# A change to a kernel

A Trainium2 kernel in raw Bass. Each change is traced through the code before it is run; then its result is given, and at the end why.

## The inputs

From the reference program:

~~~python
D_MODEL = 1024
BATCH = 1
SEQ = 128
DEPTH = 2
DEC_BATCH = 1
DEC_SEQ = 512
PAST_LEN = 128
GRID_W = 64
N_MIXERS = 2
N_CONV_LAYERS = (DEPTH + 1) // 2
N_SSD_LAYERS = DEPTH // 2
CONV_K = 31
SSM_INNER = 2 * D_MODEL
SSM_HEAD_DIM = 64
SSM_HEADS = SSM_INNER // SSM_HEAD_DIM
SSM_GROUPS = 4
HEADS_PER_GROUP = SSM_HEADS // SSM_GROUPS
D_STATE = 128
SSM_CONV_K = 5
SSM_CONV_DIM = SSM_INNER + 2 * SSM_GROUPS * D_STATE
SSM_IN_DIM = SSM_INNER + SSM_CONV_DIM + 2 * SSM_HEADS
SSD_CHUNK = 128
N_EXPERTS = 16
EXPERT_FF = D_MODEL
EC_CAPACITY_FACTOR = 2
ALPHA = (2 * DEPTH) ** 0.25
BETA = (8 * DEPTH) ** -0.25
LN_EPS = 1e-5
kernel_name = "hybrid_conv_ssd_ecmoe_diffusion_step"
~~~

The reference program's inputs, by name, type and shape:

~~~text
x_prompt: float32 [1, 128, 1024]
x_sample: float32 [1, 512, 1024]
state_ssd: float32 [1, 1, 2, 32, 64, 128]
c: float32 [1, 1024]
c_ctx: float32 [1024]
ada_w: float32 [2, 1024, 6144]
ada_b: float32 [2, 6144]
ln_mix_g: float32 [2, 1024]
ln_mix_b: float32 [2, 1024]
ln_ffn_g: float32 [2, 1024]
ln_ffn_b: float32 [2, 1024]
conv_pw1_w: float32 [1, 1024, 2048]
conv_pw1_b: float32 [1, 2048]
conv_dw_w: float32 [1, 31, 1024]
conv_dw_b: float32 [1, 1024]
conv_ln_g: float32 [1, 1024]
conv_ln_b: float32 [1, 1024]
conv_pw2_w: float32 [1, 1024, 1024]
conv_pw2_b: float32 [1, 1024]
ssd_in_w: float32 [1, 1024, 5184]
ssd_conv_w: float32 [1, 5, 3072]
ssd_conv_b: float32 [1, 3072]
ssd_dt_bias: float32 [1, 2, 32]
ssd_a_log: float32 [1, 2, 32]
ssd_d_skip: float32 [1, 32]
ssd_norm_w: float32 [1, 2048]
ssd_out_w: float32 [1, 2048, 1024]
router_w: float32 [2, 1024, 16]
moe_w_gate: float32 [2, 16, 1024, 1024]
moe_w_up: float32 [2, 16, 1024, 1024]
moe_w_down: float32 [2, 16, 1024, 1024]
~~~

## The kernel

This version passes the check below. Parts that the changes do not touch are left out, as marked.

~~~python
from contextlib import ExitStack
import numpy as np
import concourse.bass as bass
from concourse import mybir
F32 = mybir.dt.float32
F32R = mybir.dt.float32r
ALU = mybir.AluOpType
ACT = mybir.ActivationFunctionType
AX = mybir.AxisListType
P = 128
D = 1024
KC = D // P
NS = 4
NT = 5
TOK = NT * P
# ... lines 16 to 24 left out
EXPERTS = 16
# ... lines 26 to 29 left out
GC = 512
HEADS = 32
HG = 8
HD = 64
STAPS = 5
R = 3
UNIT = KC * 512
HALF = UNIT // 2
# ... lines 38 to 49 left out
U_SSD = U_MOE0 + 6 * EXPERTS
U_MOE1 = U_SSD + 4 * GROUPS
# ... lines 52 to 54 left out
for _name, _k in (("ada_b", 96), ("pw1_b", 16), ("dw_w", KC * TAPS), ("dw_b", KC), ("cln_g", KC), ("cln_b", KC),
                  ("sc_w", 24 * STAPS), ("sc_b", 24), ("norm_w", 16), ("cond", KC * 2)):
# ... lines 57 to 61 left out
def scan_tasks():
    back = [(1, c, 1, int(c > 0)) for c in range(NS - 1, -1, -1)] + [(1, NS, 0, 1)]
    fwd = [(0, c, 1, int(c < NS - 1)) for c in range(NS)] + [(0, NS, 0, 1)]
    out, last, noff, nst = [], [0, 0], 0, 0
    for task in (x for both in zip(back, fwd) for x in both):
        dr, _, off, stt = task
        out.append(task + (noff, nst, last[dr]))
# ... lines 69 to 79 left out
    def sync(self, but=0):
        self.eng.wait_ge(self.sem, self.off + self.n - but)
def build(nc, w_stream, x_in, params, consts, router, w_dt, ln_rows, pw2_b, ssd_rows, state_in, y_out, state_out):
    ctx = ExitStack()
    with ctx:
        def sb(name, shape):
            return ctx.enter_context(nc.sbuf_tensor(name, shape, F32))
# ... lines 87 to 93 stand in the diff
        par = sb("par", [P, NCOLS])
        mT = sb("mT", [P, DEPTH, 48, 2])
        csil = sb("csil", [P, KC, 2])
        gate_bc = sb("gate_bc", [P, 2, D])
        ln_gb = sb("ln_gb", [P, 2, D])
        wr = sb("wr", [P, DEPTH, KC, EXPERTS])
        st = sb("st", [P, NT, 2, 6])
        mv = sb("mv", [P, NT, 2])
        rst = sb("rst", [P, NT])
        nmean = sb("nmean", [P, 2, NT])
        tmp = sb("tmp", [P, 2, 512])
        SCR = 23472
        scr_at = (nc.sbuf_base + 31) // 32 * 32
        scr = sb("scr", [P, SCR])
        at = {"conv": 0, "moe": 0, "ssd": 0}
        def take(stage, *shape):
            n = int(np.prod(shape))
            o = at[stage]
            at[stage] = o + n
            assert at[stage] <= SCR, (stage, at[stage])
            v = scr[:, o:o + n]
            if len(shape) == 2:
                return v.rearrange("p (a b) -> p a b", b=shape[1])
            if len(shape) == 3:
                return v.rearrange("p (a b c) -> p a b c", b=shape[1], c=shape[2])
            return v
        def take_r(name, stage, *shape):
            o = (at[stage] + 7) // 8 * 8
            at[stage] = o + int(np.prod(shape))
            assert at[stage] <= SCR, (stage, at[stage])
            return nc.alloc_sbuf_tensor_at(name, [P, *shape], F32R, offset=scr_at + 4 * o)
        upad = take("conv", KC, ROWS, PITCH)
        v = take("conv", KC, TOK)
        sig = take("conv", KC, TOK)
        pconv = take("conv", 2, TOK)
        sq = take("conv", 2, TOK)
        rstd = take("conv", TOK)
        pwb = take("conv", D)
# ... lines 132 to 135 left out
        psel = take("moe", NS, 2, CAP_S)
# ... lines 137 to 140 left out
        mark = at["moe"]
        affT = take("moe", TOK)
        work = take("moe", TOK)
        pos = take("moe", TOK)
# ... lines 145 to 147 left out
        at["moe"] = mark
        out_s = [take_r(f"out_s_{n}", "moe", D) for n in "hl"]
        out_p = [take_r(f"out_p_{n}", "moe", D) for n in "hl"]
        PT = take_r("PT", "moe", SAMPLE)
        PT_p = take_r("PT_p", "moe", P)
        xin_h = take_r("xin_h", "moe", 2, KC, SLOTS)
        xin_l = take_r("xin_l", "moe", 2, KC, SLOTS)
        hidT_h = take_r("hidT_h", "moe", KC, SLOTS)
        hidT_l = take_r("hidT_l", "moe", KC, SLOTS)
        w_h = [take_r(f"w_h{i}", "moe", 4, 512) for i in range(NB)]
# ... lines 158 to 163 stand in the diff
        BT = take("ssd", TOK)
        CT = take("ssd", TOK)
        dt = take("ssd", NT, 64)
        da = take("ssd", NT, 64)
        Ex = take("ssd", NT, 192)
        wst = take("ssd", NT, 64)
        srow = take("ssd", 160)
# ... lines 171 to 181 stand in the diff
        at["ssd"] = mark
        aM = take("ssd", 4, 512)
        Em = take("ssd", 4, 512)
# ... lines 185 to 197 stand in the diff
        m_le, m_ge = cst[:, C_LE:C_LE + P], cst[:, C_GE:C_GE + P]
        m_gt, m_lt = cst[:, C_GT:C_GT + P], cst[:, C_LT:C_LT + P]
        ones, mean_w = cst[:, C_ONE:C_ONE + P], cst[:, C_MEAN:C_MEAN + P]
        iota = cst[:, C_IOTA:C_IOTA + CAP_S]
        def par_v(name, *shape):
# ... lines 203 to 206 left out
        pw1_b = par_v("pw1_b")
        dw_w = par_v("dw_w", TAPS)
        dw_b = par_v("dw_b")
        cln_g, cln_b = par_v("cln_g"), par_v("cln_b")
        sc_w, sc_b = par_v("sc_w", STAPS), par_v("sc_b")
# ... lines 212 to 218 stand in the diff
            logits_mm lg_ready exp_ready aff_ready aff_tr posm_ready pos_tr psel_ready acol_ready out_split gather_mm xin_ready
            high_ready low_dve low_pool xsplit gated gu_mm silu_ready hid_ready hidT_tr hidT_ready down_mm down_out pt_tr pt_ready comb_mm comb_added
            dtr_mm dt_a dt_b dt_c da_ready cum_mm ex_ready cproj_mm raw_ready cconv_ready xf_ready xtr_mm xs_a xs_v
            z_mm z_silu y_z rms_a rms_b y_normed ytr_mm yT_ready out_mm out_added cb_mm cbm_ready y_init
            aM_ready seg_mm exp_m m_ready xd_ready yd_mm yd_added xw_ready off_mm off_added st_mm prev_ready
# ... lines 224 to 237 left out
        def glu(c, eng, step, gated, n_gated):
            i = (c // 4) * 8 + 4 + c % 4
            step.eng.wait_ge(s["glu_a"], i + 1)
            step(eng.tensor_tensor(upad[:, c, 0:8, HALO:HALO + GRID_W], upad[:, c, 0:8, HALO:HALO + GRID_W],
                                   sig[:, c, 0:SAMPLE].rearrange("p (r w) -> p r w", w=GRID_W), ALU.mult))
            step(eng.tensor_tensor(upad[:, c, 8, HALO:PITCH], upad[:, c, 8, HALO:PITCH],
                                   sig[:, c, SAMPLE:SAMPLE + PITCH - HALO], ALU.mult))
            step.sync()
            eng.tensor_tensor(upad[:, c, 9, 0:PITCH - HALO], upad[:, c, 9, 0:PITCH - HALO],
                              sig[:, c, SAMPLE + GRID_W - HALO:TOK], ALU.mult).then_inc(gated, 1)
# ... lines 248 to 251 left out
        def _(sp):
            sp.dma_start(par[:, :], params).then_inc(s["par_loaded"], 16)
            for j in range(R):
                sp.dma_start(ring[j][:, :], w_stream[j]).then_inc(landed[j], 16)
                if j == 0:
                    sp.dma_start(cst[:, :], consts).then_inc(s["cst_loaded"], 16)
            sp.dma_start(X[:, :, :], x_in).then_inc(s["x_loaded"], 16)
            def used(u):
# ... lines 260 to 267 left out
                if U_SSD <= u < U_MOE1:
                    g, k = (u - U_SSD) // 4, (u - U_SSD) % 4
                    return ((s["cproj_mm"], 6 * g + 2), (s["cproj_mm"], 6 * g + 6), (s["z_mm"], NT * (g + 1)),
                            (s["out_mm"], 2 * NT * (g + 1)))[k]
# ... lines 272 to 279 left out
            def load(u, p=0):
# ... lines 281 to 283 left out
                sp.dma_start(ring[j][:, 0:w], w_stream[p * 12 + u, :, 0:w]).then_inc(landed[j], 16)
# ... lines 285 to 300 left out
        def _(pe):
            def unit_wait(u0, k, p=0):
                j = (u0 + k) % R
                pe.wait_ge(landed[j], 16 * ((u0 + k) // R + 1) + p * (16 * 12 // R))
                return ring[j][:, :].rearrange("p (k n) -> p k n", n=512)
            def ada(L, u0):
# ... lines 307 to 312 left out
                for u in range(12):
# ... lines 314 to 320 left out
                    if u:
                        if L == 0 and u == 1:
                            pe.wait_ge(s["cst_loaded"], 16)
# ... lines 324 to 328 left out
            def build_hT(b, behind=None):
                if b == 0:
                    pe.wait_ge(s["x_loaded"], 16)
# ... lines 332 to 378 left out
            for i, k in enumerate(CONV_ORDER[:5] + list(CONV_POOL) + CONV_ORDER[5:]):
                if k in CONV_ORDER:
                    pe.wait_ge(s["conv_ready"], CONV_ORDER.index(k) + 1)
                else:
                    pe.wait_ge(s["conv_pool"], CONV_POOL.index(k) + 1)
# ... lines 384 to 392 left out
            pe.wait_ge(s["pwb_loaded"], 16)
# ... lines 394 to 502 left out
            def moe(L, u0):
                b = 2 * L + 1
                pe.wait_ge(s["wr_loaded"], 16)
# ... lines 506 to 512 left out
                pe.wait_ge(s["lgT_ready"], L + 1)
# ... lines 514 to 516 left out
                ins.then_inc(s["logits_tr"], 1)
# ... lines 518 to 540 left out
            pe.wait_ge(s["ssdp_loaded"], 32)
# ... lines 542 to 573 left out
            for g in range(GROUPS):
# ... lines 575 to 578 left out
                pe.wait_ge(landed[j0], 16 * (u0 // R + 1))
# ... lines 580 to 628 left out
                def ydiag(i):
# ... lines 630 to 632 left out
                    pe.wait_ge(s["m_ready"], 2 * n + 2)
# ... lines 634 to 649 left out
                for i, (dr, c, off, stt, noff, nst, prev) in enumerate(scan_tasks()):
                    noff += 8 * g
                    nst += 8 * g
                    if off:
# ... lines 654 to 657 left out
                        pe.wait_ge(s["state_loaded"], 32 * (g + 1))
                        if prev:
                            pe.wait_ge(s["prev_ready"], 8 * g + prev)
                        pe.matmul(bank[4 + noff % 2][:, :], CT[:, c * P:(c + 1) * P], prevS[:, dr, :],
                                  start=True, stop=True).then_inc(s["off_mm"], 1)
                    if stt:
                        pe.wait_ge(s["xw_ready"], nst + 1)
                        if nst % 8 < 2:
                            pe.wait_ge(s["z_silu"], NT * g + 2 + nst % 8)
                        else:
                            pe.wait_ge(s["prev_ready"], nst - 1)
                        pe.matmul(bank[6 + nst % 2][:, :], Btok[:, c, :], xw[:, nst % 2, :], start=True, stop=True)\
                          .then_inc(s["st_mm"], 1)
                    if i < KC:
                        if i == 0:
                            pe.wait_ge(s["exp_m"], 20 * (g + 1))
                        z_part(g, 3, i, w_z)
                for k in range(KC):
# ... lines 676 to 704 stand in the diff
        def _(act):
            step = Steps(act, s["act_step"])
            A = nc.scalar.activation
            def ada(L):
                def bias_cols(u):
# ... lines 710 to 712 left out
                    for i in range(4):
                        c = 4 * u + i
                        A(mT[:, L, c, :], bank[6 + u % 2][:, 2 * i:2 * i + 2], ACT.Identity,
                          bias=ada_bT[:, 48 * L + c:48 * L + c + 1]).then_inc(s["mT_ready"], 1)
                for u in range(12):
# ... lines 718 to 720 left out
                    A(mrow[0:2, u % 2, :], bank[4 + u % 2][0:2, :], ACT.Copy).then_inc(s["mrow_ready"], 1)
# ... lines 722 to 724 left out
            def hT_evac(b):
                L, sh = b // 2, shift_part(b)
                act.wait_ge(s["mT_ready"], 48 * (L + 1))
                for k in range(KC):
                    act.wait_ge(s["hT_tr"], 8 * b + k + 1)
                    A(hT[:, k, 0:SAMPLE], bank[k % 2][:, :], ACT.Identity, bias=mT[:, L, sh + k, 0:1],
                      scale=mT[:, L, sh + 8 + k, 0:1]).then_inc(s["hTs_ready"], 1)
            def gate_evac(b, b0=4):
                for i in range(4):
                    act.wait_ge(s["gate_mm"], 4 * b + i + 1)
                    A(gate_bc[:, i // 2, (i % 2) * 512:(i % 2 + 1) * 512], bank[b0 + i][:, :], ACT.Copy)\
                        .then_inc(s["gate_ready"], 1)
            def normalise(b):
                for t in range(NT):
                    act.wait_ge(s["ln_stat"], NT * b + t + 1)
                    r = rst[:, t:t + 1]
                    step(A(r, r, ACT.Sqrt))
                    step.sync()
                    step(A(nmean[:, 1, t:t + 1], nmean[:, 0, t:t + 1], ACT.Copy, scale=r))
                    step.sync()
                    A(X[:, t, :], X[:, t, :], ACT.Identity, bias=nmean[:, 1, t:t + 1], scale=r)\
                        .then_inc(s["ln_normed"], 1)
            act.wait_ge(s["par_loaded"], 16)
            A(csil[:, :, :].rearrange("p a b -> p (a b)"), cond, ACT.Silu).then_inc(s["cond_ready"], 1)
# ... lines 749 to 752 left out
            for i in range(16):
# ... lines 754 to 756 left out
                if (i // 4) % 2 == 0:
                    bias = pw1_b[:, c:c + 1]
                    step(A(upad[:, c, 0:8, HALO:HALO + GRID_W], a[:, :].rearrange("p (r w) -> p r w", w=GRID_W),
                           ACT.Identity, bias=bias))
                    step(A(upad[:, c, 8, HALO:PITCH], b[:, 0:PITCH - HALO], ACT.Identity, bias=bias))
                    step.sync()
                    A(upad[:, c, 9, 0:PITCH - HALO], b[:, GRID_W - HALO:P], ACT.Identity, bias=bias).then_inc(s["glu_a"], 1)
                else:
# ... lines 765 to 767 left out
                    A(sig[:, c, SAMPLE:TOK], b[:, 0:P], ACT.Sigmoid, bias=bias).then_inc(s["glu_a"], 1)
            ada(1)
            for k in range(KC):
# ... lines 771 to 773 left out
                A(sq[:, k % 2, :], v[:, k, :], ACT.Square).then_inc(s["sq_ready"], 1)
            act.wait_ge(s["var_ready"], 2)
            A(rstd, rstd, ACT.Sqrt).then_inc(s["rstd_ready"], 1)
# ... lines 777 to 795 left out
            def high(L, u0, p, e, m):
# ... lines 797 to 799 left out
                act.wait_ge(landed[j], 16 * ((u0 + u) // R + 1) + p * (16 * 12 // R))
# ... lines 801 to 808 left out
                A(w_h[m % NB][:, :, :], src, ACT.Copy).then_inc(s["high_ready"], 1)
            def silu(L, p, e, h):
# ... lines 811 to 814 left out
                A(hid[0:SLOTS, h, :], bank[2 * h][0:SLOTS, :], ACT.Silu).then_inc(s["silu_ready"], 1)
            def down_evac(L, p, e, h):
# ... lines 817 to 820 left out
                A(bk[0:SLOTS, :], bk[0:SLOTS, :], ACT.Copy, scale=gcol[0:SLOTS, e:e + 1]).then_inc(s["gated"], 1)
                act.wait_ge(s["gated"], 2 * Ei + (h + 1))
                A(out_s[0][64 * e:64 * e + CAP_S, c], bk[0:CAP_S, :], ACT.Copy).then_inc(s["down_out"], 1)
                A(out_p[0][32 * e:32 * e + CAP_P, c], bk[CAP_S:SLOTS, :], ACT.Copy).then_inc(s["down_out"], 1)
            def pair(L, u0, p, last):
                Pi = 8 * L + p
                for e in range(2):
# ... lines 828 to 840 left out
                    if e == 0:
# ... lines 842 to 845 left out
                        A(gcol[0:SLOTS, :], bank[1][0:SLOTS, P:P + 2], ACT.Copy).then_inc(s["pt_ready"], 1)
                        A(PT[:, :], bank[0][:, :], ACT.Copy).then_inc(s["pt_ready"], 1)
                        A(PT_p[0:64, :], bank[1][0:64, 0:P], ACT.Copy).then_inc(s["pt_ready"], 1)
# ... lines 849 to 857 left out
            def moe(L, u0):
# ... lines 859 to 861 left out
                A(lg, lg, ACT.Exp).then_inc(s["exp_ready"], 1)
# ... lines 863 to 874 left out
            act.wait_ge(s["ssdp_loaded"], 32)
            A(srow[:, 64:128], srow[:, 64:128], ACT.Exp).then_inc(s["dt_b"], 1)
            act.wait_ge(s["dt_a"], 2)
            A(dtmp[:, 1, :], dtmp[:, 1, :], ACT.Exp).then_inc(s["dt_b"], 1)
            act.wait_ge(s["dt_a"], 3)
            A(dtmp[:, 2, :], dtmp[:, 2, :], ACT.Ln).then_inc(s["dt_b"], 1)
            def ssd_raw(g, j):
# ... lines 882 to 885 left out
                step(A(raw[:, i % 2, 2:2 + SAMPLE], bank[i % 2][:, :], ACT.Copy))
                step.sync()
                A(raw[:, i % 2, SAMPLE + 6:SAMPLE + 6 + P], bank[2 + i % 2][:, 0:P], ACT.Copy).then_inc(s["raw_ready"], 1)
            def ssd_silu(g, j):
# ... lines 890 to 894 left out
                A(dst, cv[:, i % 2, :], ACT.Silu).then_inc(s["xf_ready"], 1)
            def ssd_xs(g, j):
# ... lines 897 to 899 left out
                dst = Btok[:, 0:NS, :] if j == 0 else xs[:, 0:NS, (j - 2) * P:(j - 1) * P]
                A(dst, src, ACT.Copy).then_inc(s["xs_a"], 1)
            def z_silu(g, t):
                act.wait_ge(s["z_mm"], NT * g + t + 1)
                A(zt[t], bank[(0, 6, 7, 0, 1)[t]][:, :], ACT.Silu).then_inc(s["z_silu"], 1)
            def rms_sqrt(g, ts, n):
                act.wait_ge(s["rms_a"], 2 * g + n)
                A(rms[:, 1, ts], rms[:, 1, ts], ACT.Sqrt).then_inc(s["rms_b"], 1)
# ... lines 908 to 914 stand in the diff
                ssd_raw(g, 0)
                for j in range(6):
                    if j < 5:
                        ssd_raw(g, j + 1)
                    ssd_silu(g, j)
# ... lines 920 to 926 left out
                if g == 0:
                    for c in range(NT):
                        act.wait_ge(s["cum_mm"], NT)
                        o = 192 * (c % 2)
                        A(Ex[:, c, :], bank[(7, 7, 6, 6, 5)[c]][:, o:o + 192], ACT.Exp).then_inc(s["ex_ready"], 1)
                for i in range(2 * NT):
                    n = 10 * g + i
                    if n >= 2:
                        act.wait_ge(s["yd_mm"], n - 1)
                    for dr in range(2):
                        act.wait_ge(s["seg_mm"], 2 * n + dr + 1)
# ... lines 938 to 949 stand in the diff
        def _(pool):
            def moe_low(L, u0):
                with pool.Fori(0, EXPERTS) as E:
                    for m in POOL_LOW:
                        j = (u0 + m // 2) % R
                        pool.wait_ge(s["high_ready"], HALVES * (16 * L + E) + (m + 1))
                        src = ring[j][:, (m % 2) * HALF:(m % 2 + 1) * HALF].rearrange("p (k n) -> p k n", n=512)
                        nc.gpsimd.tensor_tensor(w_l[m % NB][:, :, :], src, w_h[m % NB][:, :, :].bitcast(F32),
                                                ALU.subtract).then_inc(s["low_pool"], 1)
            pool.dma_start(wr[:, :, :, :], router).then_inc(s["wr_loaded"], 16)
            pool.dma_start(pwb[0:1, :], pw2_b).then_inc(s["pwb_loaded"], 16)
            pool.dma_start(ln_gb[:, :, :], ln_rows[0:1].partition_broadcast(P)).then_inc(s["ln_loaded"], 16)
            nc.gpsimd.memset(upad.rearrange("p a b c -> p (a b c)"), 0.0).then_inc(s["upad_zero"], 1)
            pool_step = Steps(pool, s["pool_step"])
            for c in CONV_POOL:
                glu(c, nc.gpsimd, pool_step, s["glu_sig_pool"], CONV_POOL.index(c) + 1)
                out, rows = taps(c)
                pool_step(nc.gpsimd.tensor_scalar(out, rows(0), dw_w[:, c, 0:1], dw_b[:, c:c + 1], ALU.mult, ALU.add))
                for k in range(1, TAPS):
                    prod = pconv[:, k % 2, :].rearrange("p (r w) -> p r w", w=GRID_W)
                    pool_step(nc.gpsimd.tensor_scalar(prod, rows(k), dw_w[:, c, k:k + 1], None, ALU.mult))
                    pool_step.sync()
                    ins = nc.gpsimd.tensor_tensor(out, out, prod, ALU.add)
                    if k < TAPS - 1:
                        pool_step(ins)
                    else:
                        ins.then_inc(s["conv_pool"], 1)
            def ln_shift(b):
                pool.wait_ge(s["ln_loaded"], 16 * (b + 1))
# ... lines 979 to 982 left out
            for b in range(1, 4):
                pool.wait_ge(s["x_ready"], 5 * b)
                pool.wait_ge(s["ln_loaded"], 16 * b)
                pool.dma_start(ln_gb[:, :, :], ln_rows[b:b + 1].partition_broadcast(P)).then_inc(s["ln_loaded"], 16)
                if b != 2:
                    moe_low(b // 2, U_MOE0 if b == 1 else U_MOE1)
                    ln_shift(b)
                    continue
                pool.dma_start(srow, ssd_rows.partition_broadcast(P)).then_inc(s["ssdp_loaded"], 16)
# ... lines 992 to 998 stand in the diff
                            pool.wait_ge(s["off_mm"], 8 * g)
                            pool.wait_ge(s["st_out"], 32 * g)
                        pool.dma_start(prevS[:, dr, :], state_in[dr, :, g * GC:(g + 1) * GC]).then_inc(s["state_loaded"], 16)
                    pool.wait_ge(s["xs_a"], 5 * g + 5)
                    pool.wait_ge(s["xs_v"], 5 * g + 5)
                    def y_init():
                        skip = srow[:, 128 + HG * g:128 + HG * (g + 1)]
                        for t in range(NT):
                            nc.gpsimd.tensor_tensor(
                                Y[:, t, :].rearrange("p (h d) -> p h d", d=HD),
                                xs[:, t, :].rearrange("p (h d) -> p h d", d=HD),
                                skip.rearrange("p (h d) -> p h d", d=1).broadcast_to([P, HG, HD]),
                                ALU.mult).then_inc(s["y_init"], 1)
                    if g == 0:
                        pool.wait_ge(s["da_ready"], 1)
                    for i in range(2 * NT):
# ... lines 1015 to 1020 left out
                        for dr in range(2):
                            h0 = 32 * dr + HG * g + 4 * q
                            nc.gpsimd.tensor_tensor(
# ... lines 1024 to 1026 left out
                                ALU.mult).then_inc(s["aM_ready"], 1)
                    for k, (dr, c) in enumerate([x[:2] for x in scan_tasks() if x[3]]):
                        n = 8 * g + k
                        if n >= 2:
                            pool.wait_ge(s["st_mm"], n - 1)
                        if n == 0:
                            pool.wait_ge(s["dt_c"], 1)
                        h0 = 32 * dr + HG * g
                        nc.gpsimd.tensor_tensor(
# ... lines 1036 to 1041 stand in the diff
                ln_shift(2)
        @block.vector
        def _(dve):
            V = nc.vector
            step = Steps(dve, s["dve_step"])
            def link(ins):
                step(ins)
                step.sync()
            def hT_evac(b):
                L, sh = b // 2, shift_part(b)
                dve.wait_ge(s["mT_ready"], 48 * (L + 1))
                for k in range(KC):
                    dve.wait_ge(s["hT_tr"], 8 * b + k + 1)
                    V.tensor_scalar(hT[:, k, SAMPLE:TOK], bank[2 + k % 2][:, 0:P], mT[:, L, sh + 8 + k, 1:2],
                                    mT[:, L, sh + k, 1:2], ALU.mult, ALU.add).then_inc(s["hTp_ready"], 1)
            def residual(f, t, h, buf, out_sem=None):
                c = slice(h * 512, (h + 1) * 512)
                link(V.tensor_tensor(tmp[:, buf, :], f, gate_bc[:, int(t == NS), c], ALU.mult))
                ins = V.scalar_tensor_tensor(X[:, t, c], X[:, t, c], ALPHA, tmp[:, buf, :], ALU.mult, ALU.add)
# ... lines 1061 to 1064 left out
            def ln_stats(b, t):
# ... lines 1066 to 1070 left out
                step(V.tensor_scalar(nmean[:, 0, t:t + 1], mv[:, t, 0:1], -1.0, None, ALU.mult))
                link(V.tensor_scalar(rst[:, t:t + 1], mv[:, t, 1:2], EPS, None, ALU.add))
                V.reciprocal(rst[:, t:t + 1], rst[:, t:t + 1]).then_inc(s["ln_stat"], 1)
            def ln_scale(b, t):
                dve.wait_ge(s["ln_normed"], NT * b + t + 1)
                dve.wait_ge(s["ln_loaded"], 16 * (b + 1))
                V.tensor_tensor(X[:, t, :], X[:, t, :], ln_gb[:, 0, :], ALU.mult).then_inc(s["ln_scaled"], 1)
# ... lines 1078 to 1085 left out
            dve.wait_ge(s["par_loaded"], 16)
# ... lines 1087 to 1091 left out
            for chunks in CONV_DVE:
                for c in chunks:
                    glu(c, V, step, s["glu_sig"], CONV_ORDER.index(c) + 1)
                for k in range(TAPS):
                    for j, c in enumerate(chunks):
                        out, rows = taps(c)
                        if k == 0:
                            step(V.tensor_scalar(out, rows(0), dw_w[:, c, 0:1], dw_b[:, c:c + 1], ALU.mult, ALU.add))
                            continue
                        step.sync(len(chunks) - 1 - (j if k == TAPS - 1 else 0))
                        ins = V.scalar_tensor_tensor(out, rows(k), dw_w[:, c, k:k + 1], out, ALU.mult, ALU.add)
# ... lines 1103 to 1107 left out
            dve.wait_ge(s["conv_pool"], len(CONV_POOL))
            dve.wait_ge(s["mean_mm"], 1)
            for k in range(KC):
                step(V.tensor_tensor(v[:, k, 0:SAMPLE], v[:, k, 0:SAMPLE], bank[0][:, :], ALU.subtract))
                step.sync()
                V.tensor_tensor(v[:, k, SAMPLE:TOK], v[:, k, SAMPLE:TOK], bank[2][:, 0:P], ALU.subtract).then_inc(s["centered"], 1)
# ... lines 1114 to 1117 left out
            V.reciprocal(rstd[:, SAMPLE:TOK], rstd[:, SAMPLE:TOK]).then_inc(s["var_ready"], 1)
            dve.wait_ge(s["rstd_ready"], 1)
            dve.wait_ge(s["centered"], 8)
            for k in range(KC):
                V.tensor_tensor(v[:, k, :], v[:, k, :], rstd, ALU.mult).then_inc(s["normed"], 1)
# ... lines 1123 to 1175 left out
            def out_low(L, p, e, h):
# ... lines 1177 to 1181 left out
                V.tensor_tensor(out_s[1][64 * a:64 * a + CAP_S, c], bk[0:CAP_S, :],
                                out_s[0][64 * a:64 * a + CAP_S, c].bitcast(F32), ALU.subtract).then_inc(s["out_split"], 1)
                V.tensor_tensor(out_p[1][32 * a:32 * a + CAP_P, c], bk[CAP_S:SLOTS, :],
                                out_p[0][32 * a:32 * a + CAP_P, c].bitcast(F32), ALU.subtract).then_inc(s["out_split"], 1)
# ... lines 1186 to 1236 left out
            def moe(L, u0):
# ... lines 1238 to 1246 left out
                V.tensor_copy(work[0:EXPERTS, SAMPLE:TOK], bank[5][0:EXPERTS, 0:P]).then_inc(s["lgT_ready"], 1)
                dve.wait_ge(s["logits_tr"], L + 1)
# ... lines 1249 to 1252 left out
                V.tensor_tensor(lg, lgp, bc(small[:, 0, :]), ALU.subtract).then_inc(s["lg_ready"], 1)
# ... lines 1254 to 1256 left out
                V.tensor_tensor(aff, lg, bc(small[:, 2, :]), ALU.mult).then_inc(s["aff_ready"], 1)
# ... lines 1258 to 1270 left out
                V.tensor_tensor(pos[0:E, :], pos[0:E, :], work[0:E, :], ALU.mult).then_inc(s["posm_ready"], 1)
# ... lines 1272 to 1299 left out
            dve.wait_ge(s["ssdp_loaded"], 32)
# ... lines 1301 to 1324 left out
            V.scalar_tensor_tensor(da, dt, -1.0, arow, ALU.mult, ALU.mult).then_inc(s["da_ready"], 1)
# ... lines 1326 to 1349 left out
            for g in range(GROUPS):
                if g:
                    dve.wait_ge(s["out_mm"], 10 * g)
# ... lines 1353 to 1360 left out
                if g == 0:
                    dve.wait_ge(s["ex_ready"], 5)
                    V.tensor_tensor(wst, dt, Ex[:, :, 64:128], ALU.mult).then_inc(s["dt_c"], 1)
                dve.wait_ge(s["cb_mm"], g + 1)
                for dr in range(2):
# ... lines 1366 to 1370 left out
                    V.tensor_tensor(CBm[:, dr, SAMPLE:TOK], bank[5][:, 0:P], m, ALU.mult).then_inc(s["cbm_ready"], 1)
                dve.wait_ge(s["cbm_ready"], 4 * (g + 1))
                for i in range(2 * NT + 1):
                    if i < 2 * NT:
                        n = 10 * g + i
                        c, q = i // 2, i % 2
                        for dr in range(2):
# ... lines 1378 to 1381 left out
                            V.tensor_tensor(Xd[:, a, :].rearrange("p (h d) -> p h d", d=HD),
                                            xs[:, c, 256 * q:256 * (q + 1)].rearrange("p (h d) -> p h d", d=HD),
                                            dt[:, c, h0:h0 + 4].rearrange("p (h d) -> p h d", d=1).broadcast_to([P, 4, HD]),
                                            ALU.mult).then_inc(s["xd_ready"], 1)
                            dve.wait_ge(s["exp_m"], 2 * n + dr + 1)
                            V.tensor_tensor(Em[:, a, :].rearrange("p (h k) -> p h k", k=P),
                                            Em[:, a, :].rearrange("p (h k) -> p h k", k=P),
                                            CBm[:, dr, c * P:(c + 1) * P].rearrange("p (h k) -> p h k", h=1)
                                            .broadcast_to([P, 4, P]), ALU.mult).then_inc(s["m_ready"], 1)
                    if i:
# ... lines 1392 to 1395 left out
                        y = Y[:, c, 256 * q:256 * (q + 1)]
                        V.tensor_tensor(y, y, bank[4 + n % 2][:, 0:256], ALU.add).then_inc(s["yd_added"], 1)
                dve.wait_ge(s["yd_added"], 10 * (g + 1))
                dve.wait_ge(s["state_loaded"], 32 * (g + 1))
                for dr, c, off, stt, noff, nst, prev in scan_tasks():
# ... lines 1401 to 1405 left out
                    if prev:
                        dve.wait_ge(s["prev_ready"], 8 * g + prev)
                    if off:
# ... lines 1409 to 1412 left out
                        link(V.tensor_tensor(tm.rearrange("p (h d) -> p h d", d=HD),
                                             bank[4 + noff % 2][:, :].rearrange("p (h d) -> p h d", d=HD),
                                             bc(Ex[:, c, h0:h0 + HG]), ALU.mult))
                        V.tensor_tensor(Y[:, c, :], Y[:, c, :], tm, ALU.add).then_inc(s["off_added"], 1)
                    if stt:
                        pv = prevS[:, dr, :]
                        own = bank[6 + nst % 2][:, :]
                        dve.wait_ge(s["st_mm"], nst + 1)
                        if off:
                            link(V.tensor_tensor(pv.rearrange("p (h d) -> p h d", d=HD), pv.rearrange("p (h d) -> p h d", d=HD),
                                                 bc(Ex[:, c, 128 + h0:128 + h0 + HG]), ALU.mult))
                            V.tensor_tensor(pv, pv, own, ALU.add).then_inc(s["prev_ready"], 1)
                        else:
                            V.tensor_copy(pv, own).then_inc(s["prev_ready"], 1)
                dve.wait_ge(s["off_added"], 8 * (g + 1))
                def norm_y(t0, t1, n):
                    for t in range(t0, t1):
                        dve.wait_ge(s["z_silu"], NT * g + t + 1)
                        V.tensor_tensor(Y[:, t, :], Y[:, t, :], zt[t], ALU.mult).then_inc(s["y_z"], 1)
                    for t in range(t0, t1):
                        dve.wait_ge(s["y_z"], NT * g + t + 1)
                        link(V.tensor_tensor_reduce(out=tmp[:, t % 2, :], in0=Y[:, t, :], in1=Y[:, t, :], scale=1.0,
                                                    scalar=0.0, op0=ALU.mult, op1=ALU.add, accum_out=rms[:, 0, t:t + 1]))
                    link(V.tensor_scalar(rms[:, 1, t0:t1], rms[:, 0, t0:t1], 1.0 / GC, EPS, ALU.mult, ALU.add))
                    V.reciprocal(rms[:, 1, t0:t1], rms[:, 1, t0:t1]).then_inc(s["rms_a"], 1)
                    dve.wait_ge(s["rms_b"], 2 * g + n)
                    for t in range(t0, t1):
# ... lines 1440 to 1446 stand in the diff
                    dve.wait_ge(s["out_mm"], 10 * g + i + 1)
                    if g and i == 0:
                        dve.wait_ge(s["out_added"], 10 * g)
                    f = facc_s[:, t, h * 512:(h + 1) * 512]
                    V.tensor_tensor(f, f, bank[i % 8][:, :], ALU.add).then_inc(s["out_added"], 1)
# ... lines 1452 to 1456 left out
def kernel(**inputs):
# ... lines 1458 to 1466 left out
    units = np.empty((UNITS, P, UNIT), np.float32)
# ... lines 1468 to 1471 left out
    for L, u0 in ((0, U_MOE0), (1, U_MOE1)):
        v = units[u0:u0 + 6 * EXPERTS].reshape(EXPERTS, 6, P, UNIT)
# ... lines 1474 to 1478 left out
    for g in range(GROUPS):
        u = U_SSD + 4 * g
# ... lines 1481 to 1483 left out
        units[u, :, 0:UNIT // 2] = bc
        units[u, :, UNIT // 2:] = 0
        units[u + 1] = blocks(w_in[:, 2048 + g * GC:2048 + (g + 1) * GC])[0]
        units[u + 2] = blocks(w_in[:, g * GC:(g + 1) * GC])[0]
        units[u + 3] = w_out[g * GC:(g + 1) * GC].reshape(4, P, D).transpose(1, 0, 2).reshape(P, -1)
    x = np.concatenate([a["x_sample"].reshape(NS, P, D), a["x_prompt"].reshape(1, P, D)]).transpose(1, 0, 2)
    cols = {
# ... lines 1491 to 1494 left out
        "norm_w": feat(a["ssd_norm_w"][0]),
# ... lines 1496 to 1499 left out
    consts = np.concatenate([i == j, i <= j, i >= j, i > j, i < j, np.ones((P, P)), np.full((P, P), 1.0 / D),
# ... lines 1501 to 1512 left out
    for name, arr in feeds.items():
        arr = np.ascontiguousarray(arr)
        arrays[name] = arr
        args.append(nc.dram_tensor(name, arr.shape, mybir.dt.from_np(arr.dtype), kind="ExternalInput").ap())
    args.append(nc.dram_tensor("y_out", (P, NT, D), F32, kind="ExternalOutput").ap())
    args.append(nc.dram_tensor("state_out", (2, P, HEADS * HD), F32, kind="ExternalOutput").ap())
# ... lines 1519 to 1524 left out
~~~

## The check

Each version is built for the chip and then run in the instruction-level simulator with its race detector on. The run must end, and the outputs must be finite and agree with the reference within bounds. A version can fail by a data race, a semaphore race, a deadlock, NaN or inf, wrong values, a read of memory that it has not written, or a refusal by the build. The simulator fills memory that was never written with NaN and refuses most reads of bytes that still belong to an earlier tile. The race detector takes semaphore waits and drains, with what follows from them, as order. Queue order serves between TensorE's matmuls and transposes, except in the row-tile case below; on another engine it does not order a compute instruction's write after an earlier compute instruction's read, whatever the distance. It also counts as data races, when nothing orders them, two engines on one PSUM bank and 32-partition quadrant, reads included; two matmuls from different row tiles of one tiling mode into one bank and quadrant; and two Pool instructions in which different Q7 cores both read or both write the same 16 partitions, the cores being counted from each operand's start partition. A wait on an engine's compute instruction covers its earlier compute instructions. Most reads of SBUF or PSUM bytes last written under another tensor's name are refused, padding included.

## Change 1, to the kernel above

~~~diff
--- before.py
+++ after.py
@@ -87,7 +87,11 @@
         def sem(name):
             return ctx.enter_context(nc.semaphore(name))
         bank = [ctx.enter_context(nc.psum_tensor(f"bank{i}", [P, 512], F32)) for i in range(8)]
-        ring = [sb(f"ring{i}", [P, UNIT]) for i in range(R)]
+        ring, ring_low = [], []
+        for i in range(R):
+            slot_at = (nc.sbuf_base + 31) // 32 * 32
+            ring.append(sb(f"ring{i}", [P, UNIT]))
+            ring_low.append(nc.alloc_sbuf_tensor_at(f"ring_low{i}", [P, UNIT], F32R, offset=slot_at))
         X = sb("X", [P, NT, D])
         hT = sb("hT", [P, KC, TOK])
         cst = sb("cst", [P, NCONST])
@@ -158,6 +162,7 @@
         w_l = [take_r(f"w_l{i}", "moe", 4, 512) for i in range(NB)]
         facc_m = hT[:, :, :].rearrange("p a b -> p (a b)").rearrange("p (a b) -> p a b", b=D)
         facc_s = take("ssd", NT, D)
+        XS_AT = at["ssd"]
         xs = take("ssd", NT, GC)
         Y = take("ssd", NT, GC)
         Btok = take("ssd", NT, P)
@@ -171,11 +176,12 @@
         prevS = take("ssd", 2, GC)
         rms = take("ssd", 2, NT)
         mark = at["ssd"]
+        CB_AT = (mark + 7) // 8 * 8
         CBm = take("ssd", 2, NT * P)
         at["ssd"] = mark
         dtmp = take("ssd", 3, NT * 64)
         at["ssd"] = mark + 2 * NT * P
-        mark = at["ssd"]
+        mark = at["ssd"] = (at["ssd"] + 7) // 8 * 8
         raw = take("ssd", 2, SAMPLE + P + 8)
         cv = take("ssd", 2, TOK)
         xf = take("ssd", 2, TOK)
@@ -185,13 +191,21 @@
         end = at["ssd"]
         at["ssd"] = mark
         zt14 = take("ssd", 4, GC)
-        yT = take("ssd", 4, TOK)
+        yT_h = take_r("yT_h", "ssd", 4, TOK)
+        yT_l4 = take_r("yT_l4", "ssd", 4, P)
+        at["ssd"] = mark
+        yT_l = take_r("yT_l", "ssd", NS, 4, P)
         at["ssd"] = end
         Xd = take("ssd", 4, 256)
         at["ssd"] = end
         wdt = take("ssd", KC, 64)
         at["ssd"] = end + 4 * 256
+        after_xw = at["ssd"]
         xw = take("ssd", 2, GC)
+        wo_h = []
+        for at["ssd"] in (CB_AT, XS_AT, XS_AT + D, after_xw):
+            wo_h.append(take_r(f"wo_h{len(wo_h)}", "ssd", D))
+        at["ssd"] = after_xw + 2 * GC
         zt0 = take("ssd", GC)
         zt = [zt0] + [zt14[:, i, :] for i in range(4)]
         ident = cst[:, C_ID:C_ID + P]
@@ -212,7 +226,7 @@
         norm_w = par_v("norm_w")
         cond = par_v("cond")
         landed = [sem(f"slot_landed{i}") for i in range(R)]
-        names = """lgT_ready logits_tr pool_step glu_sig_pool conv_pool x_loaded par_loaded cst_loaded wr_loaded ln_loaded pwb_loaded ssdp_loaded state_loaded
+        names = """wo_high wo_low yT_low lgT_ready logits_tr pool_step glu_sig_pool conv_pool x_loaded par_loaded cst_loaded wr_loaded ln_loaded pwb_loaded ssdp_loaded state_loaded
             dve_step act_step adab_ready cond_ready ada_mm mrow_ready ada_tr mT_ready
             hT_tr hTs_ready hTp_ready gate_mm gate_ready upad_zero pw1_done glu_a glu_sig conv_ready mean_mm centered
             sq_ready var_mm var_ready rstd_ready normed v_ready f_mm f_added ln_stat ln_normed ln_scaled x_ready
@@ -676,29 +690,40 @@
                     z_part(g, 4, k, w_z)
                 j3 = (u0 + 3) % R
                 pe.wait_ge(landed[j3], 16 * ((u0 + 3) // R + 1))
-                w_o = ring[j3][:, :].rearrange("p (k n) -> p k n", n=D)
+                wo_l = ring_low[j3][:, :].rearrange("p (k n) -> p k n", n=D)
                 def turn_y(t):
                     n = NT * g + t
                     pe.wait_ge(s["y_normed"], n + 1)
-                    if t >= 2:
-                        pe.wait_ge(s["yT_ready"], 4 * (n - 1))
+                    if t == 2:
+                        pe.wait_ge(s["prev_ready"], 8 * (g + 1))
+                    if t == NS:
+                        pe.wait_ge(s["yT_low"], 4 * (NT * g + 1))
                     for i in range(4):
-                        ins = pe.transpose(bank[4 + t % 2][:, i * P:(i + 1) * P], Y[:, t, i * P:(i + 1) * P], ident)
+                        ins = pe.transpose(bank[4 + t % NS][:, i * P:(i + 1) * P], Y[:, t, i * P:(i + 1) * P], ident)
                     ins.then_inc(s["ytr_mm"], 1)
                 for t in range(NS):
                     turn_y(t)
+                pe.wait_ge(s["wo_high"], 4 * (g + 1))
                 pe.wait_ge(s["z_silu"], NT * (g + 1))
                 pe.wait_ge(s["prev_ready"], 8 * (g + 1))
                 for i in range(2 * NT):
                     t, h = i // 2, i % 2
                     if i == 4:
                         turn_y(NS)
-                    pe.wait_ge(s["yT_ready"], 4 * (NT * g + (NT if i >= 4 else t + 1)))
+                    pe.wait_ge(s["yT_low"], 4 * (NT * g + (NT if i >= 4 else t + 1)))
                     if i >= 8:
                         pe.wait_ge(s["out_added"], 10 * g + i - 7)
+                    n = slice(h * 512, (h + 1) * 512)
                     for k in range(4):
-                        ins = pe.matmul(bank[i % 8][:, :], yT[:, k, t * P:(t + 1) * P], w_o[:, k, h * 512:(h + 1) * 512],
-                                        start=(k == 0), stop=(k == 3))
+                        yh = yT_h[:, k, t * P:(t + 1) * P]
+                        yl = yT_l[:, t, k, :] if t < NS else yT_l4[:, k, :]
+                        pe.matmul(bank[i % 8][:, :], yh, wo_h[k][:, n], start=(k == 0), stop=False)
+                        pe.matmul(bank[i % 8][:, :], yl, wo_h[k][:, n], start=False, stop=False)
+                    for k in range(4):
+                        if i == 0:
+                            pe.wait_ge(s["wo_low"], 4 * g + k + 1)
+                        ins = pe.matmul(bank[i % 8][:, :], yT_h[:, k, t * P:(t + 1) * P], wo_l[:, k, n],
+                                        start=False, stop=(k == 3))
                     ins.then_inc(s["out_mm"], 1)
             moe(1, U_MOE1)
         @block.scalar
@@ -908,7 +933,7 @@
             def yT_evac(g, t):
                 act.wait_ge(s["ytr_mm"], NT * g + t + 1)
                 for i in range(4):
-                    A(yT[:, i, t * P:(t + 1) * P], bank[4 + t % 2][:, i * P:(i + 1) * P], ACT.Copy,
+                    A(yT_h[:, i, t * P:(t + 1) * P], bank[4 + t % NS][:, i * P:(i + 1) * P], ACT.Copy,
                       scale=norm_w[:, 4 * g + i:4 * g + i + 1]).then_inc(s["yT_ready"], 1)
             for g in range(GROUPS):
                 act.wait_ge(s["upad_zero"], g + 2)
@@ -938,12 +963,21 @@
                         A(Em[:, 2 * (n % 2) + dr, :], bank[2 * dr + n % 2][:, :], ACT.Exp).then_inc(s["exp_m"], 1)
                 for t in range(1, NS):
                     z_silu(g, t)
+                j3 = (U_SSD + 4 * g + 3) % R
+                act.wait_ge(landed[j3], 16 * ((U_SSD + 4 * g + 3) // R + 1))
+                act.wait_ge(s["m_ready"], 20 * (g + 1))
+                for k in range(4):
+                    if k == 1:
+                        act.wait_ge(s["xw_ready"], 8 * (g + 1))
+                    if k == 3:
+                        act.wait_ge(s["st_mm"], 8 * (g + 1))
+                    A(wo_h[k][:, :], ring[j3][:, k * D:(k + 1) * D], ACT.Copy).then_inc(s["wo_high"], 1)
                 rms_sqrt(g, slice(0, NS), 1)
                 z_silu(g, NS)
-                for t in range(NS):
+                for t in range(NT):
+                    if t == 3:
+                        rms_sqrt(g, slice(NS, NT), 2)
                     yT_evac(g, t)
-                rms_sqrt(g, slice(NS, NT), 2)
-                yT_evac(g, NS)
             normalise(2)
             moe(1, U_MOE1)
         @block.gpsimd
@@ -992,7 +1026,7 @@
                 pool.dma_start(wdt, w_dt).then_inc(s["ssdp_loaded"], 16)
                 for g in range(GROUPS):
                     if g:
-                        pool.wait_ge(s["y_z"], NT * g)
+                        pool.wait_ge(s["out_mm"], 10 * g)
                     nc.gpsimd.memset(raw, 0.0).then_inc(s["upad_zero"], 1)
                     for dr in range(2):
                         if g:
@@ -1036,6 +1070,12 @@
                             xw[:, n % 2, :].rearrange("p (h d) -> p h d", d=HD), xs[:, c, :].rearrange("p (h d) -> p h d", d=HD),
                             wst[:, c, h0:h0 + HG].rearrange("p (h d) -> p h d", d=1).broadcast_to([P, HG, HD]),
                             ALU.mult).then_inc(s["xw_ready"], 1)
+                    j3 = (U_SSD + 4 * g + 3) % R
+                    for k in range(4):
+                        pool.wait_ge(s["wo_high"], 4 * g + k + 1)
+                        w = slice(k * D, (k + 1) * D)
+                        nc.gpsimd.tensor_tensor(ring_low[j3][:, w], ring[j3][:, w], wo_h[k][:, :].bitcast(F32),
+                                                ALU.subtract).then_inc(s["wo_low"], 1)
                     for dr, n in ((1, 7), (0, 8)):
                         pool.wait_ge(s["prev_ready"], 8 * g + n)
                         pool.dma_start(state_out[dr, :, g * GC:(g + 1) * GC], prevS[:, dr, :]).then_inc(s["st_out"], 16)
@@ -1440,7 +1480,16 @@
                         V.tensor_scalar(Y[:, t, :], Y[:, t, :], rms[:, 1, t:t + 1], None, ALU.mult)\
                          .then_inc(s["y_normed"], 1)
                 norm_y(0, NS, 1)
-                norm_y(NS, NT, 2)
+                for t in range(NT):
+                    if t == 3:
+                        norm_y(NS, NT, 2)
+                    dve.wait_ge(s["yT_ready"], 4 * (NT * g + t + 1))
+                    for i in range(4):
+                        c = 4 * g + i
+                        V.scalar_tensor_tensor(yT_l[:, t, i, :] if t < NS else yT_l4[:, i, :],
+                                               bank[4 + t % NS][:, i * P:(i + 1) * P], norm_w[:, c:c + 1],
+                                               yT_h[:, i, t * P:(t + 1) * P].bitcast(F32), ALU.mult, ALU.subtract)\
+                         .then_inc(s["yT_low"], 1)
                 step.sync()
                 for i in range(2 * NT):
                     t, h = i // 2, i % 2
~~~

### Trace

1. Hunks in order.
- ring_low[0..2], F32R, is laid over ring[0..2].
- The ssd plan gains XS_AT, CB_AT, a mark rounded to 8, yT_h, yT_l4, yT_l over zt14, and wo_h[0..3] over CBm, xs and xw.
- Semaphores wo_high, wo_low and yT_low are added.
- PE: transposes use banks 4..7, then 4; out matmuls become hi*hi, lo*hi and hi*lo.
- ACT: yT_evac writes yT_h; wo_high copies are added; the second rms_sqrt moves before evac 3.
- Pool: the raw memset waits out_mm instead of y_z; four wo_low subtracts are added.
- DVE: yT_low operations are added, with norm_y(NS, NT, 2) placed at t == 3.

2. Space in floats. facc_s 5120, so XS_AT = 5120. xs 2560, Y 2560, Btok 640 reach 10880. BT, CT, dt, da, Ex, wst, srow add 3360, giving 14240. prevS gives 15264, rms 15274 = mark. CB_AT = 15280. After CBm 16554, rounded to 16560. aM and Em end at 20656, Xd at 21680 = after_xw, xw at 22704, zt0 at 23216. SCR is 23472, so 256 floats (1024 bytes) per partition remain and the assert holds.

3. Do the wo_h tiles spill? wo_h[0] is 15280..16304 inside CBm 15274..16554. wo_h[1] and [2] are 5120..7168 inside xs 5120..7680. wo_h[3] starts at 21680, a multiple of 8, and ends at 22704, exactly xw. None touches rms, Y or zt0.

4. yT_h starts at 16560+2048 = 18608, ends 21168; yT_l4 ends 21680, short of wo_h[3]. yT_l is 16560..18608, exactly zt14. yT_h and yT_l4 lie over Em and Xd. Their last PE reads, the yd matmuls, precede the transposes, and both ACT and DVE writes follow ytr_mm, directly or through yT_ready. Those reads are closed off.

5. Does wo_h[0] overwrite a live CBm? ACT waits `m_ready, 20 * (g + 1)`: 20 for g = 0, 80 for g = 3, every read of CBm. The last Xd read of xs precedes the last m_ready on DVE and is covered too. For k = 1, `xw_ready, 8 * (g + 1)` covers all xw reads of xs and the Pool's y_init work before them. For k = 3, `st_mm, 8 * (g + 1)` covers PE reads of xw.

6. What rewrites these bytes in the next group? DVE writes CBm after `out_mm, 10 * g`. Pool writes raw, aM and xw after its own out_mm wait. ACT writes xs from PE transposes issued after the out matmuls; the exact waits in ssd_xs are left out, but its upad_zero g+2 wait already follows the Pool's out_mm wait. PE had waited wo_low and yT_low, so the Pool and DVE reads are finished as well. Every such tile is written again under scr before scr reads it.

7. Does yT_l destroy zt early? yT_l[:, t] lies on zt[t+1]. For t = 0, 1, 2 DVE waits yT_ready, reached through PE's y_normed wait, which follows the DVE reads of zt[1..3]. For t = 3 the bytes are zt[4]; norm_y(4, 5, 2) has just run, and its own `y_z, NT * g + t + 1` wait covers that read. The write is ordered, not merely queued.

8. Banks. turn_y(0) and (1) use 4 and 5; y_normed follows off_added for all. turn_y(2) uses 6 after prev_ready 8(g+1), and (3) uses 7 with the same cover; the ACT reads of z in 6 and 7 preceded the st matmuls through z_silu. DVE reads bank 4+t only after ACT's four yT_ready for that t, so the two readers never share a bank. turn_y(4) rewrites bank 4 after `yT_low, 4 * (NT * g + 1)`.
Out matmuls i = 0..3 use banks 0..3: z_silu NT(g+1) frees 0 and 1, and exp_m 20(g+1) frees 2 and 3. At i = 4 the wait is yT_low 4*(5g+5), so banks 4..7 are drained. i = 8 waits out_added 10g+1, i = 9 waits 10g+2.

9. Can the new order lock? For g = 0 ACT has z_silu through t = 3, then wo_high needs m_ready 20, xw_ready 8 and st_mm 8. Those need z_silu 2 and 3 and prev_ready, all issued before or on other engines. Then rms_sqrt 1 releases y_normed 1..4, PE transposes four tiles, and ACT evacuates 0..2. DVE does yT_low 0..2, then norm_y 4 raises rms_a 2; ACT answers rms_b before evac 3. PE runs i = 0..3 on yT_low 4 and 8 and wo_low 4, then turn_y(4) on y_normed 5. ACT evac 4 and DVE yT_low 20 follow. Pool needs only wo_high 1..4, which ACT raises without waiting on Pool subtracts. For g = 3 the counts are 16, 80 and 32 with the same shape. Pool's out_mm 10g wait depends on work of group g-1 only, so no cycle appears.

10. Ring reuse. Pool reads ring[j3] and writes the same elements as ring_low after ACT's wo_high read of that slice. ACT waited landed[j3] with PE's existing formula. SP's used() waits out_mm 10(g+1), which follows wo_low 4g+4, so the next load finds every access done. ring_low's bytes read by PE are all written by the four slices of 1024, covering 4096.

11. Operands. Pool has SBUF only. The DVE scalar_tensor_tensor has one PSUM input, one SBUF input and a [P, 1] scalar, which the Trainium skill's PSUM page allows (at most one PSUM tensor input). Both matmul operands are F32R, each written by an F32R-typed output, as with w_h and w_l. Output is 512 fp32, one bank. start is only at k = 0 of the first loop and stop at the last of 12; the skill's accumulation rule is met, with one open group per bank.

12. Values. Weight slice k is 1024 wide in wo_h[k] and wo_l[:, k, :], matching the packing of w_out. norm_w columns are 4g+i in both high and low parts. Only the lo*lo product is dropped, which is tiny. slice name n does not disturb turn_y, whose n is local.

13. The riskiest access is DVE's yT_l[:, 3] over zt[4]; norm_y's y_z wait closes it. The second is wo_h over xs, closed by m_ready and xw_ready. No failing access or cycle was found, so the forecast is that the version passes, with residual risk in the left-out lines.

Verdict before the run: it passes the check (chance of passing: 85 in 100).

### Result

The version passed the check.

## Why change 1 passed

A near version failed with a data race:

~~~text
RaceCondition: Single-core race (core 0)
WRITE(yT_l_70) without proper synchronization with prior op WRITE(scr) which is Pool instruction #162, but this WRITE is only synchronized with Pool instructions through #155.
Prior Instruction I-9548 :  PL Memset wait:S[y_z]>=5 out=[dt.float32@scr_set+16560:[[23472, 128], [1, 1296]]] mode=Const constant=0  update:S[upad_zero]++1
[cut]
~~~

From that version to this one (the hunks that bear on the fault; 3 others are left out):

~~~diff
--- before.py
+++ after.py
@@ -1025,5 +1027,5 @@
                 for g in range(GROUPS):
                     if g:
-                        pool.wait_ge(s["y_z"], NT * g)
+                        pool.wait_ge(s["out_mm"], 10 * g)
                     nc.gpsimd.memset(raw, 0.0).then_inc(s["upad_zero"], 1)
                     for dr in range(2):
@@ -1479,11 +1481,12 @@
                          .then_inc(s["y_normed"], 1)
                 norm_y(0, NS, 1)
-                norm_y(NS, NT, 2)
                 for t in range(NT):
+                    if t == 3:
+                        norm_y(NS, NT, 2)
                     dve.wait_ge(s["yT_ready"], 4 * (NT * g + t + 1))
                     for i in range(4):
                         c = 4 * g + i
                         V.scalar_tensor_tensor(yT_l[:, t, i, :] if t < NS else yT_l4[:, i, :],
-                                               bank[4 + t % 2][:, i * P:(i + 1) * P], norm_w[:, c:c + 1],
+                                               bank[4 + t % NS][:, i * P:(i + 1) * P], norm_w[:, c:c + 1],
                                                yT_h[:, i, t * P:(t + 1) * P].bitcast(F32), ALU.mult, ALU.subtract)\
                          .then_inc(s["yT_low"], 1)
~~~

The easiest place to break is the overlay of yT_l on raw. Both start at `mark`, float 16560. raw spans 1296 floats, to 17856, and yT_l spans 2048, to 18608, so tiles t = 0, 1 and 2 of yT_l share bytes with raw. The Pool memset of raw for group g is held by `pool.wait_ge(s["out_mm"], 10 * g)`. The tenth out matmul of a group comes after PE's waits on all 20 yT_low increments and after its own reads of yT_l, so both the DVE writes and the PE reads are finished.

The near version waited `y_z` NT * g there, and its message shows the group 1 memset with `wait:S[y_z]>=5` at offset 16560 against a write of yT_l_70. In that version `norm_y(NS, NT, 2)` ran before the yT_l loop. Its y_z increment therefore released the memset while the group 0 low parts were still to be written, likely the first tiles. The later version also moves `norm_y` to t == 3, but y_z alone would still leave PE's reads of yT_l unordered (not run). In the kernel before the change, y_z was enough because raw overlaid aM, whose reads are finished before y_z rises, and zt, whose reads y_z covers; yT began past the end of raw.

The deciding rule comes from the check: semaphore waits with what follows from them give order, and the message applies it.

On a chip. No chip run of this version is shown, and a pass in the simulator leaves that open.

The trace in hindsight. Step 6 holds the deciding fact, "Pool writes raw, aM and xw after its own out_mm wait", with PE's yT_low wait beside it. It does not name yT_l under raw as the pair, and step 13 ranks `yT_l[:, 3]` over zt[4] as riskiest instead; the near run failed at the memset. The recounts hold: 16560 agrees with the message's offset, the plan ends at 23216 of 23472, and there are 12 matmuls per output bank. Step 6 leans on left-out ssd_xs waits; the plan lines that step 2 counts are all printed. The pass settles, for the simulator, the doubts over the overlays, the bank reuse and the cross-engine wait cycle.

To carry over. When a new tile is laid over scratch that another engine clears for the next round, check that the clear's wait covers the last write and the last read of the new tile, not only those of the tile formerly there.
